# A change to a kernel

A Trainium2 kernel in raw Bass. Each change is traced through the code before it is run; then its result is given, and at the end why.

## The inputs

From the reference program:

~~~python
D_MODEL = 1024
BATCH = 1
SEQ = 512
DEPTH = 2
HEAD_DIM = 64
MLA_HEADS = 8
MLA_NOPE = 64
MLA_ROPE = 32
MLA_V = 64
MLA_Q_LORA = 384
MLA_KV_LORA = 256
ROPE_THETA = 10000.0
SWA_HEADS = 8
SWA_KV_HEADS = 2
SWA_WINDOW = 128
REL_BUCKETS = 32
REL_MAX_DIST = 128
FOX_HEADS = 16
D_FF = 4 * D_MODEL
D_PLE = 256
BLOCK_Q = 128
DN_ALPHA = (2 * DEPTH) ** 0.25
DN_BETA = (8 * DEPTH) ** -0.25
NORM_EPS = 1e-5
NEG_INF = -1e30
N_EVEN = (DEPTH + 1) // 2
N_ODD = DEPTH // 2
EVEN_SPLIT = (MLA_Q_LORA, MLA_KV_LORA, MLA_ROPE, SWA_HEADS * HEAD_DIM,
              SWA_KV_HEADS * HEAD_DIM, SWA_KV_HEADS * HEAD_DIM)
EVEN_IN = MLA_Q_LORA + MLA_KV_LORA + MLA_ROPE + (SWA_HEADS + 2 * SWA_KV_HEADS) * HEAD_DIM
EVEN_MIX = MLA_HEADS * MLA_V + SWA_HEADS * HEAD_DIM
ODD_SPLIT = (FOX_HEADS * HEAD_DIM, FOX_HEADS * HEAD_DIM, FOX_HEADS * HEAD_DIM, FOX_HEADS)
ODD_IN = 3 * FOX_HEADS * HEAD_DIM + FOX_HEADS
ODD_MIX = FOX_HEADS * HEAD_DIM
DEPTH_2 = 1
CHUNK = 64
N_BRANCH = 4
def setup_inputs(seed=0):
    out = dict(first_inputs(seed))
    for name, value in second_inputs(seed + 1).items():
        if name != "x":
            out[name + "_2"] = value
    return out
def setup_inputs(seed=0):
    import zlib
    import numpy as np
    out = dict(_drawn_inputs(seed))
    spreads = {}
    factors = {'ev_q_norm': 8.0,
     'ev_kv_norm': 8.0,
     'ev_sinks': 59.196,
     'ple_b_gate': 5.858,
     'norm_mem_2': 4.621,
     'rel_bias': 3.662,
     'hgrn_norm_2': 4.006,
     'pool_scale_2': 2.9}
    for name, (base, spread) in spreads.items():
        noise = np.random.default_rng([zlib.crc32(name.encode()), seed]).standard_normal(out[name].shape)
        drawn = base * np.exp(spread * noise) if base else spread * noise
        out[name] = __import__('jax').numpy.asarray(drawn.astype(out[name].dtype))
    for name, factor in factors.items():
        out[name] = (out[name] * factor).astype(out[name].dtype)
    return out
~~~

## The kernel

This version passes the check below. Parts that the changes do not touch are left out, as marked.

~~~python
import itertools
import math
from contextlib import ExitStack
import numpy as np
import concourse.bass as bass
from concourse import mybir
F32, F32R, BF16, I32 = mybir.dt.float32, mybir.dt.float32r, mybir.dt.bfloat16, mybir.dt.int32
ALU, ACT, AX = mybir.AluOpType, mybir.ActivationFunctionType, mybir.AxisListType
P = 128
T = 512
D = 1024
DT = D // P
# ... lines 13 to 15 left out
NMEM = 256
# ... lines 17 to 61 left out
        assert (sem, key) not in self.found, (sem, key)
        self.found[sem, key] = self.now[sem]
    def value(self, sem, key):
        return self.known[sem, key] if self.known is not None else 1
# ... lines 66 to 71 left out
def program(nc, known, t):
    cnt = Counts(known)
    ctx = ExitStack()
    with ctx:
        sem = {n: ctx.enter_context(nc.semaphore(n)) for n in SEMS}
# ... lines 77 to 80 left out
        evac = [ctx.enter_context(nc.semaphore(f"evac{b}")) for b in range(2)]
        PB = [ctx.enter_context(nc.psum_tensor(f"PB{i}", [P, T], F32)) for i in range(8)]
        base = nc.sbuf_base
        top = [(base + 63) // 64 * 64]
        def at(name, shape, dt, off):
            return nc.alloc_sbuf_tensor_at(name, shape, dt, offset=off)
# ... lines 87 to 96 left out
        XH = sb("XH", [P, DT, T], F32R)
        XL = sb("XL", [P, DT, T], F32R)
        acc_at = top[0]
        ACC = sb("ACC", [P, DT, T], F32)
# ... lines 101 to 103 left out
        ONES = sb("ONES", [P, P], F32)
# ... lines 105 to 107 left out
        VEC2 = sb("VEC2", [P, 64], F32)
        LBV = sb("LBV", [P, 8, 4], F32)
        EPS5 = sb("EPS5", [P, 1], F32)
        EPS6 = sb("EPS6", [P, 1], F32)
        arena = top[0]
# ... lines 113 to 119 left out
        VT = region("VT", [P, T], F32)
# ... lines 121 to 145 left out
        BIAS = region("BIAS", [P, 8, 256], F32)
# ... lines 147 to 160 left out
        BC = region("BC", [P, 2, 2, T], F32)
# ... lines 162 to 186 left out
        MK = region("MK", [P, 2, NMEM], F32)
        MV = region("MV", [P, 2, NMEM], F32)
# ... lines 189 to 208 left out
        OFF = region("OFF", [P, 3, 4, 8], F32)
        end_e = top[0]
        EE = at("EE", [P, 4, T], F32, acc_at)
# ... lines 212 to 218 stand in the diff
        SQR = at("SQR", [P, 2, T], F32, arena + 8192)
        SA = at("SA", [P, 2, T], F32, mixer)
        SG = at("SG", [P, 2, T], F32, mixer + 4096)
# ... lines 222 to 263 left out
        V2, c = {}, 0
# ... lines 265 to 272 left out
        def wait(eng, name, key):
            eng.wait_ge(sem[name], cnt.value(name, key))
        def done(ins, name, key):
            ins.then_inc(sem[name], 1)
            cnt.note(name, key)
        class Stream:
# ... lines 279 to 282 left out
            def bank(self, k, i=0, per=0):
                return (self.m + k) % 2, (self.m + k) // 2 + i * (per // 2)
        def evac_of(eng, m):
            eng.wait_ge(evac[m % 2], m // 2 + 1)
        def blocks_of(n):
            return 4 if n in HALF_TILES else BLOCKS_A.get(n, 8)
        def hi_ahead(act, st, k=0, i=0, per=0):
            s, u = st.slot(k + 3, i, per)
            n = st.n + k + 3
            if n >= total_tiles and per == 0:
                return
            nb = 8 if per else blocks_of(n)
            act.wait_ge(loaded[s], 16 * u + 16)
            if n >= 4:
                act.wait_ge(used[s], u)
            act.activation(WH[:, s, 0:nb], RAW[:, s, 0:nb], ACT.Copy).then_inc(hi_done[s], 1)
# ... lines 299 to 302 left out
        def lo_ahead(dve, st, k=0, i=0, per=0):
            if per == 0:
                if st.n + k + 3 < total_tiles:
                    lo_one(dve, st.n + k + 3)
                return
            s, u = st.slot(k + 3, i, per)
            dve.wait_ge(hi_done[s], u + 1)
            dve.tensor_tensor(WL[:, s], RAW[:, s], WH[:, s].bitcast(F32), ALU.subtract).then_inc(lo_done[s], 1)
        def lin(*args, **how):
            for _ in lin_parts(*args, **how):
                pass
        def lin_parts(pe, st, tiles, rh, rl, m=P, n=T, k0=0, mo=0, i=0, per=0, perm=0, before=None):
            b, ub = st.bank(mo, i, perm)
# ... lines 316 to 333 left out
        def lin_ready(eng, st, k=0, i=0, per=0):
            s, u = st.slot(k, i, per)
            eng.wait_ge(used[s], u + 1)
# ... lines 337 to 408 left out
        def pe_values(pe, kind, g):
# ... lines 410 to 412 left out
            if kind == "fox":
                pe.wait_ge(sem["misc_free"], cnt.value("misc_free", ("vp", g)))
            if kind == "swa" and g == 0:
                pe.wait_ge(sem["misc_free"], cnt.value("misc_free", "vs"))
            if kind == "mla":
                pe.wait_ge(sem["misc_free"], cnt.value("misc_free", ("v4", g)))
# ... lines 419 to 431 left out
                    x = pe.matmul(PB[6][e * 64:e * 64 + 64, q0 * P:q1 * P], vs[e](j), PT[:, e, j, q0 * P:q1 * P], start=first, stop=lastp)
            done(x, "pv", gp)
        def nothing(c):
# ... lines 435 to 443 stand in the diff
                if qb == 0 and c:
                    pe_values(pe, *steps[c - 1][:2])
                pe_transposes(pe, kind, g, qb)
                between(c)
            pe_values(pe, *steps[-1][:2])
        def dve_max(dve, kind, g, qb):
            for e in range(2):
# ... lines 451 to 455 left out
                if kind in ("swa", "fox"):
                    lo = (ks[0] - qb + 1) * P if kind == "swa" else 0
                    if n >= 2:
                        wait(dve, exp_read(n - 2), n - 2)
# ... lines 460 to 464 left out
                    bias = BIAS[:, h, lo:lo + w] if kind == "swa" else BC[:, g % 2, e, 0:w]
# ... lines 466 to 473 left out
        def act_exp(act, kind, g, qb, e):
# ... lines 475 to 487 left out
            else:
                act.wait_ge(sem["rowmax"], cnt.value("rowmax", n))
                done(act.activation(PR[:, e, 0:w], PB[2 + e][:, 0:w], ACT.Exp, bias=st[:, 1:2],
                                    scale=-1.0, accum_out=st[:, 2:3]), "score_free", n)
# ... lines 492 to 525 left out
        def act_attend(act, kinds, n_pairs, between=nothing):
# ... lines 527 to 538 left out
        def dve_attend(dve, kinds, n_pairs, between=nothing):
# ... lines 540 to 549 left out
        def pe_misc(pe, k, fn):
            if misc_order[k] > 0:
                pe.wait_ge(sem["misc_free"], cnt.value("misc_free", misc_keys[misc_order[k] - 1]))
            done(fn(), "misc", k)
        def small_bank_free(eng, k):
            if misc_order[k] > 0:
                eng.wait_ge(sem["misc_free"], cnt.value("misc_free", misc_keys[misc_order[k] - 1]))
# ... lines 557 to 567 left out
        def rsqrt_act(act, key, width, eps, n=T, bufs=None):
            r = (bufs or (RS, TMP, VT))[0]
            act.wait_ge(sem["misc"], cnt.value("misc", ("var", key)))
            done(act.activation(r[:, 0:n], PB[7][:, 0:n], ACT.Ln, bias=eps[:], scale=1.0 / width), "rs_ln", key)
            act.wait_ge(sem["rs_ln"], cnt.value("rs_ln", key))
            done(act.activation(r[:, 0:n], r[:, 0:n], ACT.Exp, scale=-0.5), "rs_exp", key)
        def rsqrt_dve(dve, key, width, eps, n=T, bufs=None):
            r, v, q = bufs or (RS, TMP, VT)
            dve.wait_ge(sem["rs_ln"], cnt.value("rs_ln", key))
            done(dve.tensor_scalar(v[:, 0:n], PB[7][:, 0:n], 1.0 / width, eps, ALU.mult, ALU.add), "misc_free", ("var", key))
            dve.wait_ge(sem["rs_exp"], cnt.value("rs_exp", key))
            done(dve.tensor_tensor(q[:, 0:n], r[:, 0:n], r[:, 0:n], ALU.mult), "chain_d", ("n1", key))
            dve.wait_ge(sem["misc_free"], cnt.value("misc_free", ("var", key)))
            dve.wait_ge(sem["chain_d"], cnt.value("chain_d", ("n1", key)))
            done(dve.scalar_tensor_tensor(q[:, 0:n], q[:, 0:n], -0.5, v[:, 0:n], ALU.mult, ALU.mult), "chain_d", ("n2", key))
            dve.wait_ge(sem["chain_d"], cnt.value("chain_d", ("n2", key)))
            done(dve.scalar_tensor_tensor(r[:, 0:n], q[:, 0:n], 1.5, r[:, 0:n], ALU.add, ALU.mult), "rsq", key)
            dve.wait_ge(sem["rsq"], cnt.value("rsq", key))
# ... lines 586 to 609 left out
            act.wait_ge(sem["misc"], cnt.value("misc", ("mean", key)))
# ... lines 611 to 615 left out
            act.wait_ge(sem["rs_ln"], cnt.value("rs_ln", key))
# ... lines 617 to 638 left out
                done(pool.tensor_scalar(X[:, j], ACC[:, j], VEC[:, b + j:b + j + 1], None, ALU.add), "x_full", (key, j))
        def ln_dve(dve, key, g, b):
            dve.wait_ge(sem["mn"], cnt.value("mn", key))
            dve.scalar_tensor_tensor(ACC[:, 0], PB[7][:], -1.0 / D, ACC[:, 0], ALU.mult, ALU.add)
            dve.wait_ge(sem["varb"], cnt.value("varb", key))
# ... lines 644 to 648 left out
            dve.wait_ge(sem["rs_exp"], cnt.value("rs_exp", key))
            done(dve.scalar_tensor_tensor(PB[7][:], PB[7][:], -0.5, TMP[:], ALU.mult, ALU.mult), "chain_d", ("n2", key))
            dve.wait_ge(sem["chain_d"], cnt.value("chain_d", ("n2", key)))
            done(dve.scalar_tensor_tensor(PB[6][:], PB[7][:], 1.5, RS[:], ALU.add, ALU.mult), "misc_free", ("mean", key))
            dve.wait_ge(sem["misc_free"], cnt.value("misc_free", ("mean", key)))
# ... lines 654 to 683 left out
        BLOCKS_A = {c: {"uq": 3, "ukv": 2}.get(ev[0], 8) for c, ev in enumerate(TILES_A)}
        misc_keys = ["bandv", "vec", "vec2", "vs", *[("bandt", k) for k in range(4)]]
        misc_keys += [ev if ev[0] != "kswap" else "kswap" for ev in WITH_SWA + WITH_MLA if ev[0] in ("var", "kswap", "qswap", "v4")]
        misc_keys += [
# ... lines 688 to 694 stand in the diff
        total_tiles = 12 + 16 + 8 + 64 + 11
        total_tiles += 1 + 24 + 8 + 64 + 11
        HALF_TILES = {103, 106, 211, 214}
# ... lines 698 to 705 left out
        M_MQ = 0
        M_IN = 2
        M_OUT = M_IN + 12 + 16 + 16 + 48 + 2 + 8
        M_OUT += 1 + 24 + 8 + 48 + 2 + 8
        M_MQ = M_OUT + 4
# ... lines 711 to 719 left out
        def bank_ready(eng, m):
            if m >= 2:
                eng.wait_ge(evac[m % 2], m // 2)
        M_FOX = M_IN + 103
        M_LN = {"ln1_0": M_IN + 36, "ln2_0": M_IN + 86, "ln1_1": M_IN + 127, "ln2_1": M_IN + 177}
        MEM_TURNED = {1: (0, 1), 2: (2, 3)}
# ... lines 726 to 778 left out
                sp.wait_ge(sem["rn"], cnt.value("rn", ("mixpre", DT - 1)))
# ... lines 780 to 805 left out
            sp.wait_ge(sem["zeroed"], cnt.value("zeroed", "relb"))
# ... lines 807 to 831 left out
            sp.wait_ge(sem["misc_free"], cnt.value("misc_free", "bandv"))
            sp.dma_start(band_dram, BV).then_inc(sem["band_out"], 16)
            sp.dma_start(CST[:, 0:C_OH - C_ANTI], t["tab_a"][:, C_ANTI:C_OH]).then_inc(sem["small_in"], 16)
            sp.wait_ge(sem["zeroed"], cnt.value("zeroed", "vrow"))
# ... lines 836 to 865 left out
                        sp.wait_ge(sem["varb"], cnt.value("varb", "ln2_1"))
# ... lines 867 to 905 left out
            pool.wait_ge(sem["zeroed"], cnt.value("zeroed", "kr"))
# ... lines 907 to 916 left out
                pool.wait_ge(sem["sq2"], cnt.value("sq2", ("mixpre", j)))
# ... lines 918 to 921 left out
                pool.wait_ge(sem["sq2"], cnt.value("sq2", ("mem", k)))
                if k > 1:
                    pool.wait_ge(sem["memsum"], cnt.value("memsum", k - 1))
                done(pool.tensor_tensor(SQM[:, 0:2], SQM[:, 0:2], SQM[:, 2 * k:2 * k + 2], ALU.add), "memsum", k)
# ... lines 926 to 932 left out
            pool.wait_ge(sem["rn"], cnt.value("rn", ("mixpre", DT - 1)))
            done(pool.memset(PZ[:, :, 0:16], 0.0), "zeroed", "pz")
            done(pool.memset(TMP[:], 1.0), "zeroed", "tmp")
            pool.wait_ge(sem["zeroed"], cnt.value("zeroed", "tmp"))
# ... lines 937 to 954 left out
                pool.wait_ge(sem["sq2"], cnt.value("sq2", ("mixpost", j)))
# ... lines 956 to 958 left out
                pool.wait_ge(sem["sq2"], cnt.value("sq2", ("gain", j)))
# ... lines 960 to 963 left out
                pool.wait_ge(sem["rn"], cnt.value("rn", ("mixpost", j)))
                done(pool.tensor_tensor(X[:, j], X[:, j], ACC[:, j], ALU.add), "hx", ("mixpost", j))
            for j in range(1, DT - 1):
                pool.wait_ge(sem["sq2"], cnt.value("sq2", ("ffnpost", j)))
# ... lines 968 to 971 left out
        def _(pe):
            st = Stream()
            def turn(key, src, n_in):
                def go():
                    for k in range(n_in):
                        x = pe.transpose(PB[7][:, k * P:k * P + P], src[:, k * P:k * P + P], ID[:])
                    return x
                pe_misc(pe, key, go)
            def turn_in(key, src):
                b, ub = st.bank(0)
                if st.m >= 2:
                    pe.wait_ge(evac[b], ub)
# ... lines 984 to 990 left out
            for k in range(TT):
                pe.wait_ge(sem[f"x_in{k}"], 16)
                for j in range(DT):
                    if k == 0 and j == DT - 1:
                        pe.wait_ge(sem["misc_free"], cnt.value("misc_free", "bandv"))
# ... lines 996 to 999 left out
            def lin1(nk, rh, rl, m=P, before=None):
                lin(pe, st, [nk], rh, rl, m, before=before)
                st.n += 1
                st.m += 1
            def x_before(key):
                return lambda k: wait(pe, "x_lo", (key, k))
            def sum_squares(key, src, n, width=T, ones=None):
                def go():
                    for j in range(n):
                        pe.wait_ge(sem["sq2"], cnt.value("sq2", (key, j)))
                        x = pe.matmul(PB[7][:, 0:width], (ONES if ones is None else ones)[:], src[:, j], start=j == 0, stop=j == n - 1)
                    return x
                pe_misc(pe, ("var", key), go)
            def mem_turn(k):
                def go():
                    for j in range(2 * k, 2 * k + 2):
                        for r in range(2):
                            x = pe.transpose(PB[7][:, (j % 2 * 2 + r) * P:(j % 2 * 2 + r + 1) * P], MIN[:, r, j * P:j * P + P], ID[:])
                    return x
                pe.wait_ge(sem["mem_in"], 32)
# ... lines 1020 to 1030 stand in the diff
                    pass
# ... lines 1032 to 1057 stand in the diff
                    def go():
                        for e in range(2):
                            r = slice(e * 64, e * 64 + 64)
                            x = pe.matmul(PB[7][r], PW[r, j], PO[r, j], start=True, stop=True)
                        return x
                    pe.wait_ge(sem["pooled"], cnt.value("pooled", j))
                    pe_misc(pe, ("pw", j), go)
                def mem_between(c):
                    if c in (2, 3):
                        pool_out(c - 2)
                    if c in (4, 5):
                        evac_of(pe, st.m - 1)
                        turn(("iwt", "svt")[c - 4], VT, 4)
                    if c < 7:
# ... lines 1072 to 1079 stand in the diff
                    n = N_GATE[br] + 3 * (o // 2) + 1
                    pe.wait_ge(lo_done[n % 4], n // 4 + 1)
                    for k in range(2):
# ... lines 1083 to 1104 left out
                def gated(br):
                    for o in range(DT):
                        yield from gate_parts(br, o)
                        if o == 0:
                            if br == 1:
                                pe.wait_ge(sem["misc_free"], cnt.value("misc_free", ("pw", 1)))
                            else:
                                pe.wait_ge(sem["o_lo"], cnt.value("o_lo", pair_of("mem" if br == 3 else "dsa", 1)))
# ... lines 1113 to 1146 left out
                pe.wait_ge(sem["misc_free"], cnt.value("misc_free", "svt"))
# ... lines 1148 to 1192 left out
                pe.wait_ge(sem["misc_free"], cnt.value("misc_free", ("hv", 1)))
# ... lines 1194 to 1202 left out
                for pr in range(2):
                    def go(pr=pr):
                        pe.wait_ge(sem["sq2"], cnt.value("sq2", ("hg", pr)))
                        return pe.matmul(PB[7][:], BONE[:], OS[:, pr], start=True, stop=True)
# ... lines 1207 to 1223 left out
                    pe.wait_ge(sem["sq2"], cnt.value("sq2", ("mixpost", DT - 1)))
# ... lines 1225 to 1228 left out
                pe.wait_ge(sem["sq2"], cnt.value("sq2", ("gain", DT - 1)))
# ... lines 1230 to 1277 left out
                            pe.wait_ge(sem["sq2"], cnt.value("sq2", ("ffnpost", DT - 1)))
# ... lines 1279 to 1284 left out
            pe.wait_ge(sem["zeroed"], cnt.value("zeroed", "ones"))
# ... lines 1286 to 1297 left out
            def out_half(rh, rl, o, last=None):
                b, ub = st.bank(0)
# ... lines 1300 to 1318 left out
            def fill(events):
                for what, i in events:
# ... lines 1321 to 1336 left out
                    elif what == "var":
                        def go():
                            js = range(3) if i == "cq" else range(3, 5)
                            for j in js:
                                pe.wait_ge(sem["sq"], cnt.value("sq", j))
                                x = pe.matmul(PB[7][:], ONES[:], SQC[:, j] if j < 3 else SQK[:, j - 3], start=j == js[0], stop=j == js[-1])
                            return x
                        pe_misc(pe, ("var", i), go)
                    elif what == "kswap":
                        pe.wait_ge(sem["zeroed"], cnt.value("zeroed", "kr"))
# ... lines 1347 to 1401 left out
            def ple(l):
                def proj(outs):
                    s, u = st.slot(0)
                    pe.wait_ge(lo_done[s], u + 1)
                    for i, o in enumerate(outs):
                        b = 2 + o % 5
                        if o >= 5:
                            pe.wait_ge(sem["pj_free"], cnt.value("pj_free", (l, o - 5)))
# ... lines 1410 to 1419 left out
                def gate(o):
                    def ahead(k):
                        if k == 4 and o in (2, 3):
                            mem_turn(2 * o - 3)
# ... lines 1424 to 1430 stand in the diff
                        proj(what)
                    elif what == 0:
                        lin_pair(XH, XL, x_before(f"ln2_{l}"))
# ... lines 1434 to 1474 left out
        def _(act):
# ... lines 1476 to 1480 left out
            act.wait_ge(sem["zeroed"], cnt.value("zeroed", "eps"))
# ... lines 1482 to 1493 left out
            def nxt():
                st.n += 1
                st.m += 1
            def skip():
                hi_ahead(act, st)
                nxt()
            def out_of_bank(*parts):
                b, ub = st.bank(0)
# ... lines 1502 to 1505 left out
            def event(what, i):
# ... lines 1507 to 1516 left out
                elif what in ("cq", "ckv"):
                    step()
                    b, ub = st.bank(0)
# ... lines 1520 to 1522 left out
                elif what == "ukv":
                    step()
                    b, ub = st.bank(0)
                    if i == 0:
                        act.wait_ge(sem["misc"], cnt.value("misc", "vs"))
                    elif i % 2 == 0:
                        act.wait_ge(sem["misc"], cnt.value("misc", ("v4", i // 2 - 1)))
# ... lines 1530 to 1532 left out
                        act.wait_ge(sem["zeroed"], cnt.value("zeroed", "eps"))
# ... lines 1534 to 1556 left out
            def mlp(l):
                for half in range(2):
                    for j in range(2 * half):
                        b, ub = st.bank(0)
# ... lines 1561 to 1564 left out
                    with act.Fori(0, 4) as i:
                        for k in range(4):
                            hi_ahead(act, st, k, i, 4)
                            b, ub = st.bank(k, i, 4)
                            act.wait_ge(evac[b], ub + 1)
                            act.wait_ge(sem["h_lo"], i * 4 + (HP + hb + k - 1))
                            act.activation(HS[:, k % 2], HR[:, k % 2], ACT.Square).then_inc(sem["h_sq"], 1)
                            act.wait_ge(sem["h_sq"], i * 4 + (hb + k + 1))
                            act.activation(HH[:, bass.ds(i * 4 + k, 1), :], HS[:, k % 2:k % 2 + 1], ACT.Copy).then_inc(sem["h_hi"], 1)
# ... lines 1574 to 1577 left out
            def ple(l):
# ... lines 1579 to 1586 left out
                for what in PLE_TILES:
                    hi_ahead(act, st)
                    if isinstance(what, int):
                        lin_ready(act, st)
                        b, ub = st.bank(0)
                        if what >= 2:
                            act.wait_ge(sem["pj_free"], cnt.value("pj_free", (l, what - 2)))
                        act.activation(GT[:, what % 2], PB[b][:], ACT.Tanh, bias=HB[:, l * 8 + what:l * 8 + what + 1], scale=0.5).then_inc(evac[b], 1)
                        st.m += 1
                        if what == 7 and l == 1:
# ... lines 1597 to 1610 stand in the diff
                step()
                b, ub = st.bank(0)
                for d, rows in (parts or [(dst, slice(0, P))]):
                    x = act.activation(d, PB[b][rows, 0:d.shape[-1]], ACT.Copy, scale=scale)
                x.then_inc(evac[b], 1)
                nxt()
            def squares(key, src, dst):
                for j in range(DT):
                    done(act.activation(dst[:, j], src[:, j], ACT.Square), "sq2", (key, j))
            def highs(key, src, dst):
                for j in range(DT):
# ... lines 1622 to 1639 stand in the diff
                    copy_out(PZ[:, c, 16:528])
                copy_out(IQ[:, 0])
                def mem_between(c):
                    if c < 3:
                        copy_out(IQ[:, c + 1])
                    if c in (2, 3):
                        j = c - 2
                        act.wait_ge(sem["misc"], cnt.value("misc", ("pw", j)))
                        g = V2["pool_scale_2"] + j
# ... lines 1649 to 1651 left out
                    if c == 4:
                        act.wait_ge(sem["misc"], cnt.value("misc", "iwt"))
# ... lines 1654 to 1658 left out
                def gate_act(br, o):
# ... lines 1660 to 1666 left out
                    act.activation(GTT[o % 2][:], PB[m % 2][:], ACT.Tanh, scale=0.5).then_inc(evac[m % 2], 1)
# ... lines 1668 to 1671 left out
                for r in range(24):
                    w = (r // 8 + 2) * P
                    act.wait_ge(sem["ix"], cnt.value("ix", r))
                    wait(act, *(("ixs", r - 2) if r >= 2 else ("ptrans", 143)))
# ... lines 1676 to 1698 left out
                            act.wait_ge(sem["misc"], cnt.value("misc", ("hv", 0) if k == 9 else "svt"))
# ... lines 1700 to 1774 left out
                act.wait_ge(sem["rs_ln"], cnt.value("rs_ln", "ffnpre"))
                done(act.activation(RS2[:], RS2[:], ACT.Exp, scale=-0.5), "rs_exp", "ffnpre")
                for j in range(DT):
                    act.wait_ge(sem["rn"], cnt.value("rn", ("ffnpre", j)))
# ... lines 1779 to 1831 left out
                act.wait_ge(sem["misc"], cnt.value("misc", "rms_tok"))
                done(act.activation(STAT[:, 8:12], PB[7][:, 0:4], ACT.Ln, bias=EPS6[:], scale=1.0 / D), "rs_ln", "ffnpost")
                act.wait_ge(sem["rs_ln"], cnt.value("rs_ln", "ffnpost"))
# ... lines 1835 to 1857 left out
                        act.wait_ge(sem["misc"], cnt.value("misc", ("vp", j - 1)))
# ... lines 1859 to 1876 left out
        def _(dve):
# ... lines 1878 to 1881 left out
            dve.wait_ge(sem["misc"], cnt.value("misc", "bandv"))
            done(dve.tensor_copy(BV, PB[7][0:8, 0:384]), "misc_free", "bandv")
# ... lines 1884 to 1900 left out
            def nxt():
                st.n += 1
                st.m += 1
            def skip():
                lo_ahead(dve, st)
                nxt()
            def vectors():
                dve.wait_ge(sem["misc"], cnt.value("misc", "vec"))
                done(dve.tensor_copy(VEC[:], PB[7][:, 0:P]), "misc_free", "vec")
                dve.wait_ge(sem["misc"], cnt.value("misc", "vec2"))
                done(dve.tensor_copy(VEC2[:], PB[7][:, 0:64]), "misc_free", "vec2")
                dve.wait_ge(sem["misc_free"], cnt.value("misc_free", "vec2"))
# ... lines 1913 to 1923 left out
                dve.wait_ge(sem["misc"], cnt.value("misc", swap_key))
# ... lines 1925 to 1927 left out
                done(dve.tensor_tensor(tmp[64:96, :], PB[7][64:96, :], SIN, ALU.mult), "misc_free", swap_key)
                done(dve.tensor_tensor(dst, dst, COS, ALU.mult), "chain_d", ("rc", swap_key))
                dve.wait_ge(sem["misc_free"], cnt.value("misc_free", swap_key))
# ... lines 1931 to 1933 left out
                dve.wait_ge(sem["misc"], cnt.value("misc", key))
                done(dve.tensor_copy(dst, PB[7][:].rearrange("p (j n) -> p j n", n=P)), "misc_free", key)
# ... lines 1936 to 1994 left out
            def out_last():
                for o in range(DT):
                    b, ub = st.bank(0)
# ... lines 1998 to 2005 left out
            def residual_loop(per_out, first=True):
                po = 4 // per_out
                with dve.Fori(0, 8 // po) as i:
                    for k in range(4):
                        lo_ahead(dve, st, k, i, 4)
                        if k % per_out == per_out - 1:
                            o = k // per_out
                            lin_ready(dve, st, k, i, 4)
                            b, ub = st.bank(o, i, po)
                            tile = bass.ds(i * po + o, 1)
                            bank = PB[b][:].unsqueeze(1)
# ... lines 2017 to 2020 left out
                            x.then_inc(evac[b], 1)
                st.n += 8 * per_out
                st.m += 8
            def mlp(l):
                for half in range(2):
                    for j in range(2 * half):
                        b, ub = st.bank(0)
                        dve.wait_ge(sem["pt_hi"], cnt.value("pt_hi", (l, j)))
                        dve.tensor_tensor(PTL[:, j], PB[b][:], PTH[:, j].bitcast(F32), ALU.subtract).then_inc(evac[b], 1)
                        st.m += 1
                    hb = (2 * l + half) * 16
                    with dve.Fori(0, 4) as i:
                        for k in range(4):
                            lo_ahead(dve, st, k, i, 4)
                            lin_ready(dve, st, k, i, 4)
                            b, ub = st.bank(k, i, 4)
                            dve.tensor_scalar(HR[:, k % 2], PB[b][:], 0.0, None, ALU.max).then_inc(evac[b], 1)
                            dve.wait_ge(sem["h_hi"], i * 4 + (hb + k + 1))
                            dve.tensor_tensor(HL[:, bass.ds(i * 4 + k, 1), :], HS[:, k % 2:k % 2 + 1], HH[:, bass.ds(i * 4 + k, 1), :].bitcast(F32), ALU.subtract).then_inc(sem["h_lo"], 1)
                    st.n += 16
                    st.m += 16
                    if half == 0:
                        dve.wait_ge(sem["x_full"], cnt.value("x_full", (f"ln1_{l}", DT - 1)))
                    residual_loop(2, half == 0)
            def ple(l):
# ... lines 2046 to 2050 left out
                for what in PLE_TILES:
                    lo_ahead(dve, st)
                    if isinstance(what, int):
                        o = what
                        evac_of(dve, st.m)
                        proj_wait(dve, l, o, n0)
                        dve.wait_ge(sem["x_full"], cnt.value("x_full", (f"ln2_{l}", o)))
                        if o:
                            dve.wait_ge(sem["x_new"], cnt.value("x_new", (l, o - 1)))
                        done(dve.scalar_tensor_tensor(GP[:, 0], GT[:, o % 2], 1.0, PB[2 + o % 5][:], ALU.add, ALU.mult), "pj_free", (l, o))
                        dve.wait_ge(sem["pj_free"], cnt.value("pj_free", (l, o)))
                        done(dve.scalar_tensor_tensor(X[:, o], GP[:, 0], 0.5, X[:, o], ALU.mult, ALU.add), "x_new", (l, o))
                        st.m += 1
# ... lines 2064 to 2078 stand in the diff
                po = 4 // per_out
                def body(i, per):
                    for k in range(4):
                        lo_ahead(dve, st, k, i, per)
                        if k % per_out == per_out - 1:
                            o = k // per_out
                            lin_ready(dve, st, k, i, 4)
                            b, ub = st.bank(o, i, po)
                            tile, bank = bass.ds(i * po + o, 1), PB[b][:].unsqueeze(1)
# ... lines 2088 to 2091 left out
                            x.then_inc(evac[b], 1)
# ... lines 2093 to 2096 left out
                for k in range(4):
                    s, u = st.slot(k + 3, i, 4)
                    if 4 * u + s < total_tiles:
                        dve.wait_ge(hi_done[s], u + 1)
                        dve.tensor_tensor(WL[:, s], RAW[:, s], WH[:, s].bitcast(F32), ALU.subtract).then_inc(lo_done[s], 1)
                    if k % per_out == per_out - 1:
                        o = k // per_out
                        lin_ready(dve, st, k, i, 4)
                        b, ub = st.bank(o, i, po)
# ... lines 2106 to 2110 left out
                        x.then_inc(evac[b], 1)
                st.n += 8 * per_out
                st.m += 8
            def scaled(key, src, dst, gain):
                for j in range(DT):
                    done(dve.scalar_tensor_tensor(dst[:, j], src[:, j], VEC2[:, gain + j:gain + j + 1], RS[:, 0:src.shape[-1]], ALU.mult, ALU.mult), "rn", (key, j))
            def lows(key, src, hi, lo):
                for j in range(DT):
                    dve.wait_ge(sem["r_hi"], cnt.value("r_hi", (key, j)))
                    done(dve.tensor_tensor(lo[:, j], src[:, j], hi[:, j].bitcast(F32), ALU.subtract), "r_lo", (key, j))
            def scaled_on(key, gain):
                for j in range(DT + 1):
                    if j < DT:
                        done(dve.scalar_tensor_tensor(ACC[:, j], ACC[:, j], VEC2[:, gain + j:gain + j + 1], RS[:], ALU.mult, ALU.mult), "rn", (key, j))
                    if j:
                        dve.wait_ge(sem["rn"], cnt.value("rn", (key, j - 1)))
                        done(dve.tensor_tensor(X[:, j - 1], X[:, j - 1], ACC[:, j - 1], ALU.add), "hx", (key, j - 1))
            chains = [0]
            def link(ins):
                chains[0] += 1
# ... lines 2131 to 2138 stand in the diff
                        g = V2["norm_mix_pre_2"] + j
                        done(dve.scalar_tensor_tensor(ACC[:, j], X[:, j], VEC2[:, g:g + 1], RS[:], ALU.mult, ALU.mult), "rn", ("mixpre", j))
# ... lines 2141 to 2151 stand in the diff
                evac_of(dve, M_MQ + 2)
                dve.wait_ge(sem["zeroed"], cnt.value("zeroed", "pz"))
                dve.wait_ge(sem["pw_in"], 48)
                link(dve.tensor_tensor(PA[:, :, 1:528], PZ[:, :, 1:528], PZ[:, :, 0:527], ALU.add))
                link(dve.tensor_tensor(PBf[:, :, 3:528], PA[:, :, 3:528], PA[:, :, 1:526], ALU.add))
# ... lines 2157 to 2159 left out
                link(dve.tensor_tensor(PA[:, 1, 7:528], PBf[:, 1, 7:528], PBf[:, 1, 3:524], ALU.add))
# ... lines 2161 to 2166 left out
                def mem_between(c):
# ... lines 2168 to 2176 left out
                    if c == 4:
                        dve.wait_ge(sem["misc"], cnt.value("misc", "iwt"))
                        done(dve.tensor_scalar(IWT[:], blocks[:, :, 64:72], 8 ** -0.5, None, ALU.mult), "misc_free", "iwt")
                    if c == 5:
                        dve.wait_ge(sem["misc"], cnt.value("misc", "svt"))
# ... lines 2182 to 2185 left out
                def merge(br, o):
# ... lines 2187 to 2195 left out
                    dve.scalar_tensor_tensor(gt, gt, 1.0, PB[m % 2][:], ALU.add, ALU.mult).then_inc(evac[m % 2], 1)
# ... lines 2197 to 2533 left out
~~~

## The check

Each version is built for the chip and then run in the instruction-level simulator with its race detector on. The run must end, and the outputs must be finite and agree with the reference within bounds. A version can fail by a data race, a semaphore race, a deadlock, NaN or inf, wrong values, a read of memory that it has not written, or a refusal by the build. The simulator fills memory that was never written with NaN and refuses most reads of bytes that still belong to an earlier tile.

## Change 1, to the kernel above

~~~diff
--- before.py
+++ after.py
@@ -212,7 +212,8 @@
         XX = at("XX", [P, 4, T], F32, acc_at + 8192)
         ATT = at("ATT", [P, 4, 10, P], F32, arena)
         MIN = at("MIN", [P, 2, D], F32, arena + 42 * 1024)
-        MT = at("MT", [P, DT, NMEM], F32, acc_at + 8192)
+        MRB = [at(f"MRB{c}", [P, NMEM], F32, arena + 50 * 1024 + 1024 * c) for c in range(3)]
+        MVT = at("MVT", [P, T], F32, arena + 54 * 1024)
         MH = at("MH", [P, DT, NMEM], F32R, mixer)
         ML = at("ML", [P, DT, NMEM], F32R, mixer + 8192)
         SQM = at("SQM", [P, DT, NMEM], F32, arena)
@@ -435,9 +436,11 @@
             pass
         def steps_of(kinds, n_pairs):
             return [(kind, g, qb) for kind in kinds for g in range(n_pairs) for qb in range(TT)]
-        def pe_attend(pe, kinds, n_pairs, between=nothing):
+        def pe_attend(pe, kinds, n_pairs, between=nothing, start=None):
             steps = steps_of(kinds, n_pairs)
             pe_scores(pe, *steps[0])
+            if start:
+                start()
             for c, (kind, g, qb) in enumerate(steps):
                 if c + 1 < len(steps):
                     pe_scores(pe, *steps[c + 1])
@@ -688,7 +691,7 @@
                      ("mean", "ln1_0"), ("mean", "ln2_0"),
                      *[("vp", j) for j in range(8)],
                      ("mean", "ln1_1"), ("mean", "ln2_1"), *[("memt", k) for k in range(4)],
-                     ("var", "mem"), ("var", "mixpre"), ("mv", 0), ("mv", 1), ("pw", 0), ("pw", 1), "iwt", "svt",
+                     ("var", "mixpre"), "mv", ("pw", 0), ("pw", 1), "iwt", "svt",
                      ("hv", 0), ("hv", 1), ("var", "hg0"), ("var", "hg1"), ("var", "mixpost"), "rms_tok"]
         misc_order = {k: c for c, k in enumerate(misc_keys)}
         LAYERS = 2
@@ -1020,11 +1023,12 @@
                 pe_misc(pe, ("memt", k), go)
             def mem_squares():
                 def go():
-                    pe.wait_ge(sem["memsum"], cnt.value("memsum", 3))
                     for r in range(2):
-                        x = pe.matmul(PB[7][:, 0:NMEM], ONES[:], SQM[:, r], start=r == 0, stop=r == 1)
+                        x = pe.matmul(PB[6][:, 0:NMEM], ONES[:], SQM[:, r], start=r == 0, stop=r == 1)
                     return x
-                pe_misc(pe, ("var", "mem"), go)
+                pe.wait_ge(sem["memsum"], cnt.value("memsum", 3))
+                pe.wait_ge(sem["pj_free"], cnt.value("pj_free", (1, 4)))
+                done(go(), "varb", "mem")
             def lin_pair(rh, rl, before):
                 pair = [lin_parts(pe, st, [8], rh, rl, before=before), lin_parts(pe, st, [8], rh, rl, k0=1, mo=1)]
                 for _ in itertools.zip_longest(*pair):
@@ -1032,26 +1036,30 @@
                 st.n += 2
                 st.m += 2
             def second_pe():
+                def mem_ready(k):
+                    if k % 2:
+                        pe.wait_ge(sem["misc_free"], cnt.value("misc_free", ("memt", k // 2)))
+                    else:
+                        pe.wait_ge(sem["r_lo"], cnt.value("r_lo", ("mem", k)))
                 def mem_kv(c):
-                    lin(pe, st, [8], MH, ML, n=NMEM, before=(lambda k: wait(pe, "r_lo", ("mem", k))) if c == 0 else None)
+                    lin(pe, st, [8], MH, ML, n=NMEM, before=mem_ready if c == 0 else None)
                     st.n += 1
                     st.m += 1
-                def mem_values(c):
-                    evac_of(pe, M_MQ - 4 + c)
-                    turn(("mv", c - 2), VT, 2)
                 def x_squares():
                     pe.wait_ge(sem["xsum"], cnt.value("xsum", DT - 2))
                     pe.matmul(PB[7][:], ONES[:], SUM1, start=True, stop=False)
-                    mem_kv(0)
                     pe.wait_ge(sem["sq2"], cnt.value("sq2", ("mixpre", DT - 1)))
                     return pe.matmul(PB[7][:], ONES[:], SQR[:, 1], start=False, stop=True)
+                mem_kv(0)
+                mem_kv(1)
                 pe_misc(pe, ("var", "mixpre"), x_squares)
-                for c in range(1, 4):
-                    mem_kv(c)
-                    if c >= 2:
-                        mem_values(c)
+                mem_kv(2)
+                mem_kv(3)
+                evac_of(pe, M_MQ - 2)
+                evac_of(pe, M_MQ - 1)
+                turn("mv", MVT, 4)
                 lin_pair(XH, XL, lambda k: wait(pe, "r_lo", ("mixpre", k)))
-                for c in range(3):
+                for c in range(2):
                     lin1(8, XH, XL)
                 pe.wait_ge(sem["pw_in"], 48)
                 def pool_out(j):
@@ -1072,8 +1080,8 @@
                         lin1(8, XH, XL)
                 evac_of(pe, M_MQ + 1)
                 evac_of(pe, M_MQ)
-                pe.wait_ge(sem["misc_free"], cnt.value("misc_free", ("mv", 1)))
-                pe_attend(pe, ("mem",), 2, mem_between)
+                pe.wait_ge(sem["misc_free"], cnt.value("misc_free", "mv"))
+                pe_attend(pe, ("mem",), 2, mem_between, lambda: lin1(8, XH, XL))
                 def branch_out(br, o):
                     m = branch_bank(br, o)
                     bank_ready(pe, m)
@@ -1424,7 +1432,7 @@
                     if l == 1 and o in (2, 3):
                         mem_turn(2 * o - 4)
                     lin1(8, XH, XL, before=ahead if l == 1 else None)
-                    if l == 1 and o == 4:
+                    if l == 1 and o == 6:
                         mem_squares()
                 for what in PLE_TILES:
                     if isinstance(what, tuple):
@@ -1597,14 +1605,12 @@
                             act.preload_act_table_set(LN_TABLE)
                         if what:
                             after(what - 1)
-                        for k in MEM_TURNED.get(what - 1, ()) if l == 1 else ():
-                            act.wait_ge(sem["misc_free"], cnt.value("misc_free", ("memt", k)))
-                            done(act.activation(SQM[:, 2 * k:2 * k + 2], MT[:, 2 * k:2 * k + 2], ACT.Square), "sq2", ("mem", k))
-                        if l == 1 and what == 5:
-                            act.wait_ge(sem["zeroed"], cnt.value("zeroed", "eps6"))
-                            rsqrt_act(act, "mem", D, EPS6, NMEM)
-                        if l == 1 and what == 6:
-                            highs("mem", MT, MH)
+                        for k in MEM_TURNED.get(what, ()) if l == 1 else ():
+                            act.wait_ge(sem["misc"], cnt.value("misc", ("memt", k)))
+                            for j in range(2 * k, 2 * k + 2):
+                                g = V2["norm_mem_2"] + j
+                                done(act.activation(MH[:, j], PB[7][:, j % 2 * NMEM:(j % 2 + 1) * NMEM], ACT.Copy, scale=VEC2[:, g:g + 1]), "r_hi", ("mem", j))
+                            done(act.activation(SQM[:, 2 * k:2 * k + 2], PB[7][:].rearrange("p (j n) -> p j n", n=NMEM), ACT.Square), "sq2", ("mem", k))
                     st.n += 1
                 after(DT - 1)
             def copy_out(dst, parts=None, scale=1.0):
@@ -1622,18 +1628,22 @@
                     act.wait_ge(sem["rn"], cnt.value("rn", (key, j)))
                     done(act.activation(dst[:, j], src[:, j], ACT.Copy), "r_hi", (key, j))
             def second_act():
-                copy_out(MK[:, 0])
+                act.wait_ge(sem["zeroed"], cnt.value("zeroed", "eps6"))
+                act.wait_ge(sem["varb"], cnt.value("varb", "mem"))
+                done(act.activation(MRB[0][:], PB[6][:, 0:NMEM], ACT.Ln, bias=EPS6[:], scale=1.0 / D), "rs_ln", "mem")
+                act.wait_ge(sem["rs_ln"], cnt.value("rs_ln", "mem"))
+                done(act.activation(MRB[0][:], MRB[0][:], ACT.Exp, scale=-0.5), "rs_exp", "mem")
+                hi_ahead(act, st)
+                nxt()
+                hi_ahead(act, st)
+                nxt()
                 rsqrt_act(act, "mixpre", D, EPS6)
-                copy_out(MK[:, 1])
-                act.wait_ge(sem["rn"], cnt.value("rn", ("mixpre", 0)))
-                done(act.activation(XH[:, 0], ACC[:, 0], ACT.Copy), "r_hi", ("mixpre", 0))
-                copy_out(VT[:, 0:NMEM])
-                for j in range(1, DT):
+                for j in range(DT):
                     act.wait_ge(sem["rn"], cnt.value("rn", ("mixpre", j)))
                     done(act.activation(XH[:, j], ACC[:, j], ACT.Copy), "r_hi", ("mixpre", j))
-                    if j == 3:
-                        act.wait_ge(sem["misc"], cnt.value("misc", ("mv", 0)))
-                        copy_out(VT[:, 0:NMEM])
+                    if j in (0, 2):
+                        hi_ahead(act, st)
+                        nxt()
                 for c in range(2):
                     copy_out(MQ[:, c], scale=-0.125)
                 for c in range(2):
@@ -2064,15 +2074,12 @@
                         if o:
                             after(o - 1)
                         for k in MEM_TURNED.get(o, ()) if l == 1 else ():
-                            if k == 0:
-                                dve.wait_ge(sem["x_full"], cnt.value("x_full", ("ln2_1", DT - 1)))
-                            dve.wait_ge(sem["misc"], cnt.value("misc", ("memt", k)))
-                            done(dve.tensor_copy(MT[:, 2 * k:2 * k + 2], PB[7][:].rearrange("p (j n) -> p j n", n=NMEM)), "misc_free", ("memt", k))
-                        if l == 1 and o == 5:
-                            rsqrt_dve(dve, "mem", D, 1e-6, NMEM)
-                            scaled("mem", MT, MT, V2["norm_mem_2"])
-                        if l == 1 and o == 6:
-                            lows("mem", MT, MH, ML)
+                            dve.wait_ge(sem["sq2"], cnt.value("sq2", ("mem", k)))
+                            for j in range(2 * k, 2 * k + 2):
+                                g = V2["norm_mem_2"] + j
+                                dve.wait_ge(sem["r_hi"], cnt.value("r_hi", ("mem", j)))
+                                x = dve.scalar_tensor_tensor(ML[:, j], PB[7][:, j % 2 * NMEM:(j % 2 + 1) * NMEM], VEC2[:, g:g + 1], MH[:, j].bitcast(F32), ALU.mult, ALU.subtract)
+                                done(x, *(("misc_free", ("memt", k)) if j % 2 else ("r_lo", ("mem", j))))
                     st.n += 1
                 after(DT - 1)
             def to_acc_loop(per_out, add):
@@ -2131,8 +2138,20 @@
                 done(ins, "chain_d", ("link", chains[0]))
                 dve.wait_ge(sem["chain_d"], cnt.value("chain_d", ("link", chains[0])))
             def second_dve():
-                skip()
-                skip()
+                def mem_scaled(dst):
+                    lo_ahead(dve, st)
+                    lin_ready(dve, st)
+                    b, ub = st.bank(0)
+                    dve.tensor_tensor(dst, PB[b][:, 0:NMEM], MRB[0][:], ALU.mult).then_inc(evac[b], 1)
+                    nxt()
+                dve.wait_ge(sem["rs_ln"], cnt.value("rs_ln", "mem"))
+                link(dve.tensor_scalar(MRB[1][:], PB[6][:, 0:NMEM], 1.0 / D, 1e-6, ALU.mult, ALU.add))
+                dve.wait_ge(sem["rs_exp"], cnt.value("rs_exp", "mem"))
+                link(dve.tensor_tensor(MRB[2][:], MRB[0][:], MRB[0][:], ALU.mult))
+                link(dve.scalar_tensor_tensor(MRB[2][:], MRB[2][:], -0.5, MRB[1][:], ALU.mult, ALU.mult))
+                link(dve.scalar_tensor_tensor(MRB[0][:], MRB[2][:], 1.5, MRB[0][:], ALU.add, ALU.mult))
+                mem_scaled(MK[:, 0])
+                mem_scaled(MK[:, 1])
                 rsqrt_dve(dve, "mixpre", D, 1e-6)
                 for j in range(DT + 1):
                     if j < DT:
@@ -2141,11 +2160,13 @@
                     if j:
                         dve.wait_ge(sem["r_hi"], cnt.value("r_hi", ("mixpre", j - 1)))
                         done(dve.tensor_tensor(XL[:, j - 1], ACC[:, j - 1], XH[:, j - 1].bitcast(F32), ALU.subtract), "r_lo", ("mixpre", j - 1))
-                    if j in (3, 5):
-                        c = (j - 3) // 2
-                        skip()
-                        dve.wait_ge(sem["misc"], cnt.value("misc", ("mv", c)))
-                        done(dve.tensor_copy(MV[:, :, c * P:(c + 1) * P], PB[7][:, 0:NMEM].rearrange("p (j n) -> p j n", n=P)), "misc_free", ("mv", c))
+                    if j in (0, 1):
+                        mem_scaled(MVT[:, j * NMEM:(j + 1) * NMEM])
+                    if j == 4:
+                        dve.wait_ge(sem["misc"], cnt.value("misc", "mv"))
+                        turned = PB[7][:].rearrange("p (c j n) -> p c j n", c=2, n=P)
+                        dve.tensor_copy(MV[:, :, 0:P], turned[:, 0])
+                        done(dve.tensor_copy(MV[:, :, P:2 * P], turned[:, 1]), "misc_free", "mv")
                 for c in range(4):
                     skip()
                 evac_of(dve, M_MQ + 3)
~~~

### Trace

**Step 1. Inventory of hunks.**
- Buffers: `MT` goes. `MRB[0..2]` (1 KiB each, arena+50..53 KiB) and `MVT` (2 KiB, arena+54..56 KiB) arrive.
- `pe_attend` gains a `start` call after the first scores.
- `misc_keys`: `("var","mem")`, `("mv",0)`, `("mv",1)` go; `"mv"` arrives.
- `mem_squares` targets `PB[6]` and signals `varb`; it moves from gate 4 to gate 6.
- `second_pe`: `mem_kv(0)` and `mem_kv(1)` precede the mixpre sum, and one `"mv"` turn reads `MVT`. One of three `lin1` calls moves to `start`.
- ACT in `ple`: writes `MH`, with a VEC2 gain, and `SQM` straight from `PB[7]`, at `what` 1 and 2.
- `second_act`: Ln/Exp into `MRB[0]`; four `copy_out` calls become `hi_ahead` + `nxt`, two before `rsqrt_act` and one each after j=0 and j=2.
- DVE in `ple`: writes `ML` from `PB[7]`, signals `r_lo` (even j) or `misc_free` (odd j).
- `second_dve`: finishes the rsqrt in `MRB`; four `mem_scaled` calls replace four `skip` calls, the last two at j=0 and j=1; two `"mv"` copies at j=4.

**Step 2. Addresses of MRB and MVT.** `MIN` is 2·1024·4 = 8 KiB at arena+42 KiB, ending at 50 KiB, where `MRB[0]` starts. `MRB[2]` ends at 53 KiB and `MVT` spans 54..56 KiB, so these do not overlap. Which regions of the arena lie underneath is in left-out lines, so nothing is concluded there.

**Step 3. Is the delayed scaling right?** `MH` + `ML` = gain·mem. The omitted factor depends only on the memory token, which is the free index of `PB[b][:, 0:NMEM]`. `MRB[0]`, from an all-ones matmul, holds the same value on every partition per token, so multiplying after the projection is equivalent. `SQM` squares the raw `PB[7]`, as `MT` was raw before. The turn puts j%2 in the upper index and r in the lower: `(j % 2 * 2 + r) * P`. Slice `j % 2 * NMEM` matches it.

**Step 4. Operands.** `scalar_tensor_tensor(ML[:, j], PB[7]..., gain, MH..., mult, subtract)` has one PSUM tensor input, within the limit the Trainium skill's PSUM page gives for VectorE. The ACT Copy takes a [P,1] scale, which its ScalarE page allows. These fit.

**Step 5. Does ACT at `what`=1 stall PE?** ACT waits for `misc` of memt 0 and 1. PE turns memt 0 before gate 2's `lin1`, and memt 1 at its block k=4. Gate 2 uses gate 0's bank, already evacuated. memt 1 needs `misc_free` of memt 0. DVE gives that at o=1, after ACT's `r_hi` 0, 1 and `sq2`, which ACT issues before waiting for memt 1. Gate 2's weights come from `hi_ahead`, three tiles ahead. `PLE_TILES` itself is left out, so the distance is not fully visible; no cycle shows in the printed lines. k=2,3 at `what`=2 repeats this with gate 3.

**Step 6. PB[7] and the K-block waits.** DVE waits for `sq2` and each `r_hi` before reading, so ACT and DVE do not read the bank together. `mem_ready(5)` waits for `misc_free` of memt 2, posted with `ML[:, 5]`; `mem_ready(4)` waits for `r_lo` of 4. Every `ML` block has its signal.

**Step 7. PB[6].** Projections use `2 + o % 5`; only o=4 uses bank 6. `mem_squares` waits for `pj_free` (1,4), available before gate 6 ends. ACT's Ln reads it, then DVE after `rs_ln`. The next writer, `pe_values`, follows the `"mv"` wait, which follows DVE's work. That closes it.

**Step 8. Weight pipeline in the second layer's opening.** Let n0 be the tile index at `mem_kv(0)`. Each `hi_ahead(act, st)` makes the high part of tile st.n+3; each `lo_ahead(dve, st)` calls `lo_one` for st.n+3. `lo_one`'s body is left out, but the low part is RAW minus `WH`. The printed per-loop form waits for `hi_done[s]`, so it cannot run before that tile's high part.

ACT's order:
- `hi_ahead` n0+3, `hi_ahead` n0+4, `rsqrt_act`;
- j=0: wait `rn` 0, XH 0, `hi_ahead` n0+5;
- j=1: wait `rn` 1, XH 1;
- j=2: wait `rn` 2, XH 2, `hi_ahead` n0+6.

DVE's order:
- `mem_scaled(MK0)`: low n0+3; `mem_scaled(MK1)`: low n0+4; `rsqrt_dve`;
- j=0: `rn` 0, then `mem_scaled`: low n0+5;
- j=1: `rn` 1, XL 0, then `mem_scaled`: low n0+6;
- j=2: `rn` 2.

**Step 9. Do the first three trips run?** Tile n0+4 needs `used` of n0, supplied by `mem_kv(0)`. PE does `mem_kv(0)` and `mem_kv(1)` before the mixpre sum, so `rsqrt_act` gets its `misc`. At j=0, DVE issues `rn` 0 first, ACT answers with XH 0 and high n0+5. `mem_kv(2)` has its bank, since MK0 was evacuated. These run.

**Step 10. The fourth.** At j=1 DVE waits for the high part of n0+6. ACT issues it only in `if j in (0, 2)` at j=2, after `act.wait_ge(sem["rn"], cnt.value("rn", ("mixpre", j)))` with j=2. That count is posted by DVE's own j=2 instruction, behind the blocked `lo_ahead` on its in-order queue. Could another increment serve? `hi_done` for n0+6 in slot (n0+6)%4 needs that tile's own increment, as its slot's previous one was n0+2. `rn` (mixpre, 2) is written only by the printed DVE line. Could the tile bound skip it? The second layer's 16 or more later tiles put n0+6 well below `total_tiles`. The old code had DVE take n0+6 at j=5, after `rn` 5, with ACT producing it after `rn` 3. Moving DVE to j=1 with ACT only at j=2 closes a cycle.

**Step 11. Remaining places, briefly.** The `"mv"` turn waits for both evacuations, and its copy layout (c, j, n) matches `MVT`'s order. The moved `lin1` keeps the tile and bank order. XH's old readers end before `rn` 0, through the `used` waits in `mem_scaled`.

**Step 12. Weighing.** The DVE/ACT cycle over tile n0+6 holds on every schedule. Hidden arena overlaps under `MRB` are only possible. The forecast is a hang: DVE waits for `hi_done`, ACT waits for `rn` 2, and PE then starves.

Verdict before the run: it deadlocks (chance of passing: 4 in 100).

### Result

The version deadlocked.

~~~text
DeadlockException: Deadlock detected!
simulate(): machine quiescent with 30 timeline(s) still parked — deadlock:
  core 0 I-12357: parked on SemWait { wait: SyncWait { sync_type: semaphore, id: 169, ant_name: Some("rn"), wait_mode: sem_ge_imm, wait_value: Some(3), wait_reg: None }, receive_overhead_ns: 8 }
  core 0 I-1347: parked on SemWait { wait: SyncWait { sync_type: semaphore, id: 169, ant_name: Some("rn"), wait_mode: sem_ge_imm, wait_value: Some(8), wait_reg: None }, receive_overhead_ns: 35 }
  core 0 I-15755: parked on SemWait { wait: SyncWait { sync_type: semaphore, id: 215, ant_name: Some("hi_done1"), wait_mode: sem_ge_imm, wait_value: Some(57), wait_reg: None }, receive_overhead_ns: 7 }
[cut]
~~~

## Trying a fix

Step 10 names this fault. `rn` at 3 is ACT's wait for ("mixpre", 2); `hi_done1` at 57 means slot 1, u = 56, tile 225 = n0+6, which DVE awaits at j=1. The high part must move to ACT's j=1, matching DVE's `if j in (0, 1)` and keeping its early evacuations.

~~~diff
--- before.py
+++ after.py
@@ -1642,5 +1642,5 @@
                     act.wait_ge(sem["rn"], cnt.value("rn", ("mixpre", j)))
                     done(act.activation(XH[:, j], ACC[:, j], ACT.Copy), "r_hi", ("mixpre", j))
-                    if j in (0, 2):
+                    if j in (0, 1):
                         hi_ahead(act, st)
                         nxt()
~~~

At j=1 ACT needs only `rn` 1, which DVE issues before its fourth `mem_scaled`. Tile n0+6 then needs `used` of n0+2, from `mem_kv(2)`, whose bank was freed by the `MK[:, 0]` evacuation, so no cycle remains. Counts and tile order stay the same. The remaining risk is a fault that the hang hid: the arena bytes under `MRB` and `MVT`, whose other owners are left out, or numerical error. That risk is moderate. Chance of passing: 77 in 100.

The patched version passed the check.

The pass confirms that moving ACT's high part to j=1 cures the cycle, though it was not run on a chip. The patch adds no wait and gives up no part of the change; on ACT's queue it only moves this high part, with its waits, ahead of the `rn` 2 wait and the copy to `XH[:, 2]`. Letting DVE take its fourth `mem_scaled` at j=2 instead, after `rn` 2, is another place to mend by the code. The arena overlap that the forecast feared over left-out lines did not show in the run.

## Why change 1 failed

The rule comes from the code, with in-order queues from the Trainium skill's TensorE page (ScalarE and VectorE are strict FIFO): an engine may wait for another's work on a tile only if that work needs nothing the waiting engine issues later. In the earlier kernel DVE took this tile at j=5, and ACT made its high part after `rn` 3, which DVE had posted by then. The failing version would hang on a chip too (not run), because the queues and semaphore counts are the same.

The trace in hindsight. Steps 8 to 10 decided it, and their trips recount correctly.

One passage in Step 10 reaches a true conclusion that the printed lines do not support: "The second layer's 16 or more later tiles put n0+6 well below `total_tiles`". The tiles of `second_pe` follow the two layers counted in the printed sum, which is 111 + 108 = 219, below tile 225. The bound is likely raised in left-out lines; the parked `hi_done1` wait shows that DVE really asks for this tile.

Step 8 rested on `lo_one`, left out; the same wait supports it. Step 2's arena doubt is settled for the simulator only, since the patched version keeps those addresses and passes. The runs showed no second fault.

To carry over. When work on a tile is split between two in-order engines that also exchange other results, list for each tile the place in each engine's order where it is handled, and check that nothing the producer must pass to get there needs, directly or through a third engine, what the consumer issues after its own wait.
